# A change to a kernel

A Trainium2 kernel in Tile. Each change is traced through the code before it is run; then its result is given, and at the end why.

## The inputs

From the reference program:

~~~python
D_MODEL = 1024
BATCH = 1
SEQ = 1024
DEPTH = 1
GRID_W = 64
CTX_LEN = 256
RET_HEADS = 4
RET_DK = 128
RET_DV = 128
RET_CHUNK = 128
GLA_HEADS = 4
GLA_DK = 64
GLA_DV = 128
GLA_RANK = 16
GLA_TAU = 16.0
GLA_CHUNK = 64
RET_WIDTH = RET_HEADS * RET_DV
GLA_WIDTH = GLA_HEADS * GLA_DV
D_MIX = RET_WIDTH + GLA_WIDTH
D_FF = 2816
N_MOD = 9
ROPE_BASE = 10000.0
EPS = 1e-6
IN_WIDTHS = (RET_HEADS * RET_DK, RET_HEADS * RET_DK, RET_WIDTH, RET_WIDTH,
             GLA_HEADS * GLA_DK, GLA_HEADS * GLA_DK, GLA_WIDTH, GLA_WIDTH, GLA_RANK, GLA_RANK)
IN_COLS = sum(IN_WIDTHS)
IN_SPLITS = tuple(int(v) for v in np.cumsum(IN_WIDTHS)[:-1])
kernel_name = "hybrid_retention_gla_macaron_dit"
~~~

The reference program's inputs, by name, type and shape:

~~~text
x: float32 [1, 1024, 1024]
c: float32 [1, 1024]
ctx: float32 [1, 256, 1024]
c_ctx: float32 [1024]
ada_w: float32 [1, 1024, 9216]
ada_b: float32 [1, 9216]
norm1_w: float32 [1, 1024]
ffn1_w1: float32 [1, 1024, 2816]
ffn1_w3: float32 [1, 1024, 2816]
ffn1_w2: float32 [1, 2816, 1024]
norm2_w: float32 [1, 1024]
w_in: float32 [1, 1024, 3616]
ret_decay_f: float32 [1, 4]
ret_decay_b: float32 [1, 4]
ret_norm_w: float32 [1, 512]
gla_gate_w_f: float32 [1, 16, 256]
gla_gate_b_f: float32 [1, 256]
gla_gate_w_b: float32 [1, 16, 256]
gla_gate_b_b: float32 [1, 256]
gla_norm_w: float32 [1, 512]
w_out: float32 [1, 1024, 1024]
norm3_w: float32 [1, 1024]
ffn2_w1: float32 [1, 1024, 2816]
ffn2_w3: float32 [1, 1024, 2816]
ffn2_w2: float32 [1, 2816, 1024]
final_norm_w: float32 [1024]
~~~

## The kernel

This version passes the check below. Parts that the changes do not touch are left out, as marked.

~~~python
from contextlib import ExitStack
import numpy as np
import concourse.bass as bass
import concourse.tile as tile
from concourse import mybir
from concourse._compat import with_exitstack
F32 = mybir.dt.float32
F32R = mybir.dt.float32r
AF = mybir.ActivationFunctionType
ALU = mybir.AluOpType
PSUM = bass.MemoryType.PSUM
P = 128
D = 1024
KD = D // P
DFF = 2816
NF = DFF // P
LAT = 1024
CTX = 256
EPS = 1e-6
TGS = ((0, 512), (512, 512), (1024, 256))
ALLTG = (0, 1, 2)
LATTG = (0, 1)
class Trunk:
    def __init__(self, ctx, tc, I, out):
        self.tc, self.nc, self.I, self.out = tc, tc.nc, I, out
        self.ctx = ctx
        self.uid = 0
        self.cp = ctx.enter_context(tc.tile_pool(name="cp", bufs=1))
        self.hp = ctx.enter_context(tc.tile_pool(name="hp", bufs=1))
        self.mixd = self.nc.dram_tensor("mixd", (D, LAT), F32, kind="Internal").ap()
        self.xd = self.nc.dram_tensor("xd", (D, LAT), F32, kind="Internal").ap()
        for n, s in (("cgk", (256, CTX)), ("crk", (512, CTX)), ("cgv", (CTX, 512)), ("crv", (CTX, 512)), ("s0g", (4, P, P)),
                     ("s0r", (4, P, 2, P))):
            setattr(self, n, self.nc.dram_tensor(n, s, F32, kind="Internal").ap())
    def n(self, base):
        self.uid += 1
        return f"{base}_{self.uid}"
    def tile(self, pool, shape, dtype, tag, bufs=1):
        return pool.tile(shape, dtype, tag=tag, name=self.n(tag), bufs=bufs)
    def split(self, src, hi, lo, eng=None):
        nc = self.nc
        nc.scalar.activation(hi, src, AF.Copy)
        (eng or nc.vector).tensor_tensor(out=lo, in0=src, in1=hi.bitcast(F32), op=ALU.subtract)
    def load_w(self, src, pool=None, eng=None):
        nc = self.nc
        wc, nraw, nw = self.ring
        n = src.shape[1]
        raw = self.tile(self.wp, [P, wc], F32, "raw", nraw)[:, :n]
        hi = self.tile(pool or self.wp, [P, wc], F32R, "whi", 1 if pool else nw)[:, :n]
        lo = self.tile(pool or self.wp, [P, wc], F32R, "wlo", 1 if pool else nw)[:, :n]
        with self.tc.high_priority(offset=0 if eng else WPRI):
            nc.sync.dma_start(raw, src)
            self.split(raw, hi, lo, eng)
        return hi, lo
    def mm3(self, ps, wa, xa, start, stop):
        nc = self.nc
        nc.tensor.matmul(ps, wa[0], xa[0], start=start, stop=False)
        nc.tensor.matmul(ps, wa[0], xa[1], start=False, stop=False)
        nc.tensor.matmul(ps, wa[1], xa[0], start=False, stop=stop)
    def consts(self):
        nc, I, cp = self.nc, self.I, self.cp
        self.ones = self.tile(cp, [P, P], F32, "ones")
        nc.vector.memset(self.ones, 1.0)
        self.mhalf = self.tile(cp, [P, 8], F32, "mhalf")
        nc.vector.memset(self.mhalf, -0.5)
        self.ident = self.tile(cp, [P, P], F32, "ident")
        nc.sync.dma_start(self.ident, I["ident"])
        self.cols = self.tile(cp, [P, I["cols"].shape[1]], F32, "cols")
        nc.sync.dma_start(self.cols, I["cols"])
    def cond(self):
        self.mod = [self.tile(self.cp, [P, 72], F32, "modl"), self.tile(self.cp, [P, 40], F32, "modc")]
        self.cs = [self.cond_row("c"), self.cond_row("c_ctx")]
    def cond_row(self, name):
        nc = self.nc
        t = self.tile(self.dp, [P, D], F32, "cond" + name)
        nc.sync.dma_start(t[0:1], self.I[name])
        for o in (0, 512):
            ps = self.psB()
            nc.tensor.matmul(ps, self.ones[0:1, :], t[0:1, o:o + 512], start=True, stop=True)
            nc.scalar.activation(t[:, o:o + 512], ps, AF.Silu)
        return t
    def mod_col(self, j, ctxs, pool=None):
        nc = self.nc
        hs = []
        for o in (0, 512):
            t = self.tile(self.dp, [P, 512], F32, "ada", 3) if pool is None else self.tile(pool, [P, 512], F32, "ada", 5)
            nc.sync.dma_start(t, self.I["adaT"][j, :, o:o + 512])
            hs.append(t)
        w = {1: "norm1_w", 4: "norm2_w", 7: "norm3_w"}.get(j // 8)
        for s in ctxs:
            m = self.mod[s][:, j:j + 1]
            for i, t in enumerate(hs):
                junk = self.tile(self.dp, [P, 512], mybir.dt.bfloat16, "junk", 1)
                nc.vector.tensor_tensor_reduce(out=junk, in0=t, in1=self.cs[s][:, 512 * i:512 * i + 512], scale=1.0,
                                               scalar=m if i else self.col("ada_b")[:, j:j + 1],
                                               op0=ALU.mult, op1=ALU.add, accum_out=m)
            if w:
                nc.vector.tensor_scalar(out=m, in0=m, scalar1=1.0, scalar2=self.col(w)[:, j % 8:j % 8 + 1],
                                        op0=ALU.add, op1=ALU.mult)
            elif j // 8 in (2, 8):
                nc.vector.tensor_scalar(out=m, in0=m, scalar1=0.5, scalar2=None, op0=ALU.mult)
    def mcol(self, m, s=0):
        return self.mod[s][:, 8 * m:8 * m + 8]
    def col(self, name):
        o, n = COLS[name]
        return self.cols[:, o:o + n]
    def scr(self, pool, tag, bufs=2):
        if self.small:
            return self.tile(pool, [P, CTX], F32, {"nacc": "ghi2", "nrb": "ghi2"}.get(tag, "glo2"), 2)
        return self.tile(pool, [P, 512], F32, tag, bufs)
    def rstd(self, xk, n, pool):
        nc = self.nc
        nb = n // P
        acc = self.scr(pool, "nacc", 1)
        for k in range(KD):
            if k == 0:
                nc.scalar.activation(acc[:, :n], xk[k], AF.Square)
            else:
                sq = self.scr(pool, "nsq")
                nc.scalar.activation(sq[:, :n], xk[k], AF.Square)
                nc.vector.tensor_tensor(out=acc[:, :n], in0=acc[:, :n], in1=sq[:, :n], op=ALU.add)
        ps = self.psN()
        for b in range(nb):
            nc.tensor.matmul(ps[:, b:b + 1], acc[:, b * P:(b + 1) * P], self.ones[:, 0:1], start=True, stop=True)
        r = self.tile(pool, [P, 8], F32, "nr", 2)
        nc.vector.tensor_scalar(out=r[:, :nb], in0=ps[:, :nb], scalar1=1.0 / D, scalar2=EPS, op0=ALU.mult, op1=ALU.add)
        nc.gpsimd.tensor_tensor(out=r[:, :nb], in0=r[:, :nb], in1=self.mhalf[:, :nb], op=ALU.pow)
        pr = self.psN()
        for b in range(nb):
            dg = self.tile(pool, [P, P], F32, "ndiag", 1 if self.small else 2)
            nc.vector.tensor_scalar(out=dg, in0=self.ident, scalar1=r[:, b:b + 1], scalar2=None, op0=ALU.mult)
            nc.tensor.matmul(pr[:, b * P:(b + 1) * P], self.ones, dg, start=True, stop=True)
        rb = self.scr(pool, "nrb")
        nc.scalar.copy(rb[:, :n], pr[:, :n])
        return rb[:, :n]
    def norm_k(self, tg, k, a, b, rb, pool):
        nc = self.nc
        n = TGS[tg][1]
        t = self.scr(pool, "nt")[:, :n]
        hi, lo = self.h[tg][k]
        nc.vector.scalar_tensor_tensor(out=t, in0=self.x[tg][k], scalar=a[:, k:k + 1], in1=rb, op0=ALU.mult, op1=ALU.mult)
        nc.scalar.activation(hi, t, AF.Identity, bias=b[:, k:k + 1])
        nc.vector.scalar_tensor_tensor(out=lo, in0=t, scalar=b[:, k:k + 1], in1=hi.bitcast(F32), op0=ALU.add,
                                       op1=ALU.subtract)
    def norm_mod(self, tg, a, b, pool):
        rb = self.rstd(self.x[tg], TGS[tg][1], pool)
        for k in range(KD):
            self.norm_k(tg, k, a, b, rb, pool)
    def alloc_h(self, tgs, pool):
        for tg in tgs:
            n = TGS[tg][1]
            self.h[tg] = [(self.tile(pool, [P, n], F32R, f"hh{tg}{k}"), self.tile(pool, [P, n], F32R, f"hl{tg}{k}"))
                          for k in range(KD)]
    def ffn(self, w1, w3, w2, gates, tgs, last, pool, ws, first, between=None, done=None, after=None):
        nc, I = self.nc, self.I
        g = {}
        def s1(ps, tg):
            n = TGS[tg][1]
            s = self.tile(pool, [P, 512], F32, "silu", 3)
            nc.scalar.activation(s[:, :n], ps[:, :n], AF.Silu)
            return s
        def s3(ps, s, f, tg):
            n = TGS[tg][1]
            nc.vector.tensor_tensor(out=s[:, :n], in0=s[:, :n], in1=ps[:, :n], op=ALU.mult)
            hi = self.tile(pool, [P, n], F32R, f"ghi{tg}", 2)
            lo = self.tile(pool, [P, n], F32R, f"glo{tg}", 2)
            self.split(s[:, :n], hi, lo)
            g[f, tg] = (hi, lo)
        def Y(fs, order, after=None):
            w = [self.load_w(I[w2][f]) for f in fs]
            for tg, o, n in order:
                for m in range(KD):
                    ps = self.psB()
                    for i, f in enumerate(fs):
                        self.mm3(ps[:, :n], [t[:, m * P:(m + 1) * P] for t in w[i]], [t[:, o:o + n] for t in g[f, tg]],
                                 i == 0, i == len(fs) - 1)
                    x = self.x[tg][m][:, o:o + n]
                    nc.vector.scalar_tensor_tensor(out=x, in0=ps[:, :n], scalar=gates[int(tg == 2)][:, m:m + 1],
                                                   in1=x, op0=ALU.mult, op1=ALU.add)
                if after:
                    after(tg, o, n)
        def H(w, tg):
            ps = self.psB() if tg == 2 else self.psA()
            self.proj(w, tg, ps)
            return ps
        def pair(f, tgs):
            w = self.load_w(I[w1][f])
            ss = {tg: s1(H(w, tg), tg) for tg in tgs}
            w = self.load_w(I[w3][f])
            for tg in tgs:
                s3(H(w, tg), ss[tg], f, tg)
        rng = lambda tgs: [(tg, 0, TGS[tg][1]) for tg in tgs]
        for tg in first:
            n = TGS[tg][1]
            pss = [self.psA() for _ in range(4)]
            for k in range(KD):
                for i in range(4):
                    self.mm3(pss[i][:, :n], self.wslice(ws[i], k), self.h[tg][k], k == 0, k == KD - 1)
            for f in range(2):
                s3(pss[2 * f + 1], s1(pss[2 * f], tg), f, tg)
        prev, cur = (0, 1), first
        for f in range(2, NF, 2):
            w = self.load_w(I[w1][f])
            ss = {tg: s1(H(w, tg), tg) for tg in cur}
            if f > 2 and prev:
                Y(prev, rng(cur))
            w = self.load_w(I[w3][f])
            for tg in cur:
                s3(H(w, tg), ss[tg], f, tg)
            if between:
                between(f)
            if f == 2:
                Y(prev, rng(cur))
            pair(f + 1, cur)
            prev = (f, f + 1)
            if f == 2 and cur != tgs:
                rest = [tg for tg in tgs if tg not in cur]
                Y(prev, rng(cur))
                for q in ((0, 1), (2, 3)):
                    for e in q:
                        pair(e, rest)
                    Y(q, rng(rest))
                prev, cur = None, tgs
        if done:
            done()
        Y(prev, last, after)
    def first_w(self, w1, w3, pool, eng=None):
        I = self.I
        return [self.load_w(I[n][f], pool if (n, f) == (w3, 1) else None, eng) for f in range(2) for n in (w1, w3)]
    def load_x(self, pools, tgs):
        nc, I = self.nc, self.I
        for tg in tgs:
            o, n = TGS[tg]
            self.x[tg] = []
            for k in range(KD):
                t = self.tile(pools[tg], [P, n], F32, f"x{tg}{k}")
                src = I["xT"][k * P:(k + 1) * P, o:o + n] if tg < 2 else I["ctxT"][k * P:(k + 1) * P, :]
                nc.sync.dma_start(t, src)
                self.x[tg].append(t)
    def pe_order(self):
        return self.tc.manual_schedule(engines={mybir.EngineType.PE})
    def lg_setup(self):
        nc, I, cp = self.nc, self.I, self.cp2
        x = self.tile(cp, [P, 8], F32, "lgx")
        nc.sync.dma_start(x, I["decay"].broadcast_to([P, 8]))
        e = self.tile(cp, [P, 8], F32, "lge")
        nc.vector.memset(e, float(np.e))
        u = self.tile(cp, [P, 8], F32, "lgu")
        nc.vector.tensor_scalar(out=u, in0=x, scalar1=-1.0, scalar2=None, op0=ALU.mult)
        nc.vector.tensor_tensor(out=u, in0=u, in1=x, op=ALU.min)
        nc.gpsimd.tensor_tensor(out=u, in0=e, in1=u, op=ALU.pow)
        t = self.tile(cp, [P, 8], F32, "lgt")
        nc.vector.tensor_scalar(out=t, in0=u, scalar1=2.0, scalar2=None, op0=ALU.add)
        nc.vector.reciprocal(t, t)
        nc.vector.tensor_tensor(out=u, in0=u, in1=t, op=ALU.mult)
        nc.vector.tensor_tensor(out=t, in0=u, in1=u, op=ALU.mult)
        nc.vector.tensor_scalar(out=e, in0=t, scalar1=1.0 / 19, scalar2=1.0 / 17, op0=ALU.mult, op1=ALU.add)
        for m in (15, 13, 11, 9, 7, 5, 3, 1):
            nc.vector.tensor_tensor(out=e, in0=e, in1=t, op=ALU.mult)
            nc.vector.tensor_scalar(out=e, in0=e, scalar1=1.0 / m, scalar2=None, op0=ALU.add)
        nc.vector.tensor_tensor(out=e, in0=e, in1=u, op=ALU.mult)
        nc.vector.tensor_scalar(out=x, in0=x, scalar1=0.0, scalar2=None, op0=ALU.min)
        nc.vector.scalar_tensor_tensor(out=x, in0=e, scalar=-2.0, in1=x, op0=ALU.mult, op1=ALU.add)
        self.lg = x
        self.kd = {}
        for i, (nm, s, pos) in enumerate((("f", 0, 2), ("f0", 0, 3), ("b", 4, 0), ("b1", 4, 1))):
            t = self.tile(cp, [P, 4], F32, "kd" + nm)
# ... lines 268 to 271 left out
        self.cdec = self.tile(cp, [P, 8], F32, "cdec")
        nc.scalar.activation(self.cdec, x, AF.Exp, scale=float(P))
    def mix_setup(self):
        nc, I, cp = self.nc, self.I, self.cp2
        self.tab = self.tile(cp, [P, POSC + 4], F32, "tab")
        nc.sync.dma_start(self.tab, I["tab"])
        self.lg_setup()
        self.wg = self.tile(cp, [64, 4 * P], F32, "wg")
        nc.vector.memset(self.wg, 0.0)
        wv = self.wg.rearrange("r (h d) -> r h d", h=4)
        for o in (0, 32):
            nc.sync.dma_start(wv[o:o + 16, :, 0:64], I["wgf"].rearrange("r (h d) -> r h d", h=4))
            nc.sync.dma_start(wv[o + 16:o + 32, :, 64:128], I["wgb"].rearrange("r (h d) -> r h d", h=4))
        self.p89Tc = self.tile(cp, [32, CTX], F32, "p89Tc")
        self.p89T = {}
    def masks(self, pool):
        nc = self.nc
        self.msk = {}
        for i, h in enumerate((2, 4, 8, 16)):
            t = self.tile(pool, [P, P], F32, "mskf", 1)
            nc.sync.dma_start(t, self.I["lvlmask"][i])
            m = self.tile(pool, [P, P], mybir.dt.uint8, f"msk{h}")
# ... lines 294 to 296 left out
        for h in (1, 2, 4, 8, 16):
            self.zq[h] = [self.tile(pool, [P, 512], F32, f"z{n}{h}") for n in "qk"]
            for t in self.zq[h]:
                nc.gpsimd.memset(t, 0.0)
    def wslice(self, w, k):
        return [t[:, k * P:(k + 1) * P] for t in w]
    def proj(self, w, tg, ps, ks=tuple(range(KD))):
        n = TGS[tg][1]
        for k in ks:
            self.mm3(ps[:, :n], self.wslice(w, k), self.h[tg][k], k == ks[0], k == ks[-1])
    def load_v(self, pr, gla):
        if gla and pr == 0:
            src, per, width = self.I["wgv0"], 4, 288
        else:
            src, per, width = (self.I["wgv1"] if gla else self.I["wrv"][pr]), 4, 256
        ws = [self.load_w(src[i]) for i in range(src.shape[0])]
        return lambda k: [t[:, (k % per) * width:(k % per + 1) * width] for t in ws[k // per]], width
    def proj_v(self, pr, gla, tgs, vt, pool, dst=None):
        nc = self.nc
        wk, width = self.load_v(pr, gla)
        for tg in tgs:
            n = TGS[tg][1]
            if width > 256:
                pT = self.psB()
            for c in range(n // P):
                ps = self.psA()
                for k in range(KD):
                    hh = [t[:, c * P:(c + 1) * P] for t in self.h[tg][k]]
                    self.mm3(ps[:, :width], hh, wk(k), k == 0, k == KD - 1)
                if dst is None:
                    nc.scalar.copy(vt[:, 4 * tg + c, :], ps[:, :256])
                else:
                    t = self.tile(pool, [P, 256], F32, "ce", 4)
                    nc.scalar.copy(t, ps[:, :256])
                    nc.sync.dma_start(dst[c * P:(c + 1) * P, pr * 256:(pr + 1) * 256], t)
                if width > 256:
                    r = self.tile(pool, [P, 32], F32, "p89", 2)
                    nc.scalar.copy(r, ps[:, 256:288])
                    nc.tensor.transpose(pT[:32, c * P:(c + 1) * P], r, self.ident)
            if width > 256:
                if tg == 2:
                    nc.scalar.copy(self.p89Tc, pT[:32, :n])
                else:
                    if tg == 0:
                        t = self.tile(pool, [64, n], F32, "p89T", 1)
                    self.p89T[tg] = t[32 * tg:32 * tg + 32]
                    nc.scalar.copy(self.p89T[tg], pT[:32, :n])
    def psA(self):
        return self.tile(self.pp, [P, 512], F32, "psa", 4)
    def psB(self):
        return self.tile(self.pp, [P, 512], F32, "psb", 4)
    def dup(self, dst, src, u, n):
        nc = self.nc
        s = src[64 * u:64 * u + 64, :n]
        nc.sync.dma_start(dst[0:64, :n], s)
        nc.sync.dma_start(dst[64:128, :n], s)
    def gates(self, h, p89T, n, pool, step, X, wo=0):
        nc = self.nc
        zp = self.psB()
        nc.tensor.matmul(zp[:, :n], self.wg[wo:wo + 32, h * P:(h + 1) * P], p89T, start=True, stop=True)
        bias = self.col("gla_b")[:, h:h + 1]
        a, gm = self.t2(pool), self.t2(pool)
        nc.scalar.activation(a[:, :n], zp[:, :n], AF.Abs, bias=bias)
        nc.vector.tensor_scalar(out=gm[:, :n], in0=zp[:, :n], scalar1=bias, scalar2=0.0, op0=ALU.add, op1=ALU.min)
        nc.scalar.activation(a[:, :n], a[:, :n], AF.Exp, scale=-1.0)
        nc.scalar.activation(a[:, :n], a[:, :n], AF.Ln, bias=1.0)
        nc.vector.tensor_tensor(out=gm[:, :n], in0=gm[:, :n], in1=a[:, :n], op=ALU.subtract)
        for o in range(0, n, P):
            nc.vector.tensor_tensor_scan(X[:, o:o + P], self.ones, gm[:, o:o + P], X[:, o - 1:o] if o % step else 0.0,
                                         ALU.mult, ALU.add)
        return gm
    def ctx_gla(self, h, pool):
# ... lines 369 to 375 left out
        X, E = self.t2(pool)[:, :n], self.t2(pool)[:, :n]
        gm = self.gates(h, self.p89Tc, n, pool, CTX, X)
        T = self.tile(pool, [P, 1], F32, "cT", 2)
# ... lines 379 to 388 left out
        ps = self.psB()
# ... lines 390 to 409 left out
        ps = self.psB()
# ... lines 411 to 415 left out
    def ctx_k(self, pool):
        nc, I = self.nc, self.I
        def feat(src, dst):
            w = self.load_w(src)
            ps = self.psB()
            self.proj(w, 2, ps)
            t = self.tile(pool, [P, 512], F32, "silu", 3)
            nc.scalar.copy(t[:, :CTX], ps[:, :CTX])
            nc.sync.dma_start(dst, t[:, :CTX])
        for pr in range(2):
            feat(I["wgk"][pr], self.cgk[pr * P:(pr + 1) * P])
        for h in range(4):
            feat(I["wrk"][h], self.crk[h * P:(h + 1) * P])
    def ctx_v(self, pool):
        for pr in range(2):
            self.proj_v(pr, True, (2,), None, pool, self.cgv)
        for pr in range(2):
            self.proj_v(pr, False, (2,), None, pool, self.crv)
    def t2(self, pool):
        return self.tile(pool, [P, 512], F32, "t2", NT2)
    def gate_proj(self, wsrc, pool):
        nc = self.nc
        w = self.load_w(wsrc)
        out = []
        for tg in LATTG:
            ps = self.psA()
            self.proj(w, tg, ps)
            t = self.tile(pool, [P, 512], F32, "sg", 4)
            nc.scalar.activation(t, ps, AF.Silu)
            out.append(t)
        return out
    def finish(self, on, tg, wcol, sg, hb, pool):
# ... lines 448 to 451 left out
        if sg is None:
            t = self.tile(pool, [P, 512], F32, "qk", 8)
# ... lines 454 to 459 left out
    def pow_half(self, r, ss, scale):
        nc = self.nc
        n = r.shape[1]
        nc.vector.tensor_scalar(out=r, in0=ss, scalar1=scale, scalar2=EPS, op0=ALU.mult, op1=ALU.add)
        nc.gpsimd.tensor_tensor(out=r, in0=r, in1=self.mhalf[:, :n], op=ALU.pow)
    def gla_proj_pair(self, pr, pool):
        nc, I = self.nc, self.I
        vt = self.tile(pool, [P, 8, 256], F32, "vt", 2)
        self.proj_v(pr, True, LATTG, vt, pool)
        qk = []
        for nm in ("wgq", "wgk"):
            w = self.load_w(I[nm][pr])
            for tg in LATTG:
                ps = self.psA()
                self.proj(w, tg, ps)
                t = self.tile(pool, [P, 512], F32, "qk", 8)
# ... lines 476 to 478 left out
    def ret_proj(self, h, pool):
        nc, I = self.nc, self.I
        out = {}
        ws = [self.load_w(I[nm][h]) for nm in ("wrq", "wrk")]
        for tg in LATTG:
            rope = self.tile(pool, [P, 2, 512], F32, "rope", 1)
            nc.sync.dma_start(rope, I["rope"][:, :, tg * 512:(tg + 1) * 512])
            for i in range(2):
                ps = self.psA()
                self.proj(ws[i], tg, ps)
                raw = self.tile(pool, [P, 512], F32, "rq", 1)
                nc.scalar.activation(raw, ps, AF.Copy, scale=1.0 if i else float(P) ** -0.5)
                sw = self.tile(pool, [P, 512], F32, "rs", 1)
                for a in range(4):
                    nc.sync.dma_start(sw[32 * a:32 * a + 32], raw[32 * (a ^ 1):32 * (a ^ 1) + 32])
                t = self.tile(pool, [P, 512], F32, "qk", 8)
# ... lines 495 to 499 left out
    def gla_gates(self, h, tg, pool):
        nc = self.nc
        L = self.tile(pool, [P, 512], F32, "L", 2)
# ... lines 503 to 512 left out
        src, o, n = g, 0, 256
# ... lines 514 to 520 left out
    def gla_mix(self, h, vt, qp, kp, sg, pool):
# ... lines 522 to 525 left out
        A, B, g, L, sc, big = {}, {}, {}, {}, {}, {}
        us = slice(64 * u, 64 * u + 64)
        for tg in LATTG:
            A[tg], B[tg] = self.tile(pool, [P, 512], F32, f"A{tg}"), self.tile(pool, [P, 512], F32, f"B{tg}")
# ... lines 530 to 532 left out
        for hs in (1, 2, 4, 8, 16, 32, 64):
            blk = lambda t: t.rearrange("p (n t) -> p n t", t=2 * hs)
            lo, hi = slice(0, hs), slice(hs, 2 * hs)
            for tg in LATTG:
                a, bb = A[tg], B[tg]
                if hs <= 16:
# ... lines 539 to 554 left out
                    elif hs == 1:
                        sc[tg] = self.tile(pool, [P, 512], F32, "sc", 2)
# ... lines 557 to 574 left out
        S = self.tile(pool, [P, 16, P], F32, "S", 1)
# ... lines 576 to 578 left out
        for tg in LATTG:
# ... lines 580 to 594 left out
        U = lambda sl, c: psU[c // 4][sl, (c % 4) * P:(c % 4 + 1) * P]
# ... lines 596 to 600 left out
        for tg in LATTG:
# ... lines 602 to 609 left out
            ss = self.tile(pool, [P, 4], F32, "ss", 2)
            nc.vector.tensor_reduce(out=ss, in_=c3(sq), axis=mybir.AxisListType.X, op=ALU.add)
            r = self.tile(pool, [P, 4], F32, "rr", 2)
# ... lines 613 to 618 left out
    def ret_mix(self, h, vt, q, k, sg, pool):
# ... lines 620 to 622 left out
        dec = self.tile(pool, [P, 4, P], F32, "dec", 1)
# ... lines 624 to 629 left out
        S = self.tile(pool, [P, 16, P], F32, "S", 1).rearrange("p (d c) e -> p d c e", d=2)
# ... lines 631 to 633 left out
        for tg in LATTG:
# ... lines 635 to 640 left out
        for d, tg in ((0, 0), (1, 1), (0, 1), (1, 0)):
# ... lines 642 to 656 left out
        for tg in LATTG:
# ... lines 658 to 677 left out
            st = self.tile(pool, [P, 4, 6], F32, "bst", 2)
            mv = self.tile(pool, [P, 4, 2], F32, "bmv", 2)
# ... lines 680 to 683 left out
            r = self.tile(pool, [P, 4], F32, "rr", 2)
# ... lines 685 to 691 left out
    def lat_phase(self, pool):
        nc, I = self.nc, self.I
        self.masks(pool)
        self.late = {}
        gp, rv = {}, {}
        def gla_in(pr):
            gp[pr] = self.gla_proj_pair(pr, pool)
        def gla(h):
            sg = self.gate_proj(I["wgg"][h], pool)
            self.gla_mix(h, *gp[h // 2], sg, pool)
        def ret_in(pr):
            rv[pr] = self.tile(pool, [P, 8, 256], F32, "vt", 2)
            self.proj_v(pr, False, LATTG, rv[pr], pool)
        def ret(h, gate=True):
            q, k = self.ret_proj(h, pool)
            sg = self.gate_proj(I["wrg"][h], pool) if gate else None
            self.ret_mix(h, rv[h // 2], q, k, sg, pool)
        gla_in(0)
        for h in range(4):
            self.ctx_gla(h, pool)
        for h in range(4):
            self.ctx_ret(h, pool)
        gla(0)
        ret_in(0)
        ret(0)
        gla(1)
        ret(1)
        gla_in(1)
        gla(2)
        gla(3)
        ret_in(1)
        ret(2, False)
        ret(3, False)
        self.late_sg = {h: self.gate_proj(I["wrg"][h], pool) for h in (2, 3)}
    def dump(self, tiles):
        for tg in LATTG:
            o, n = TGS[tg]
            for k in range(KD):
                self.nc.sync.dma_start(self.out[k * P:(k + 1) * P, o:o + n], tiles[tg][k])
    def mixed_in(self, pool):
        nc = self.nc
        for tg in LATTG:
            for k in KORD:
                if (k, tg) in self.late:
                    raw = self.late[k, tg]
                    nc.vector.tensor_tensor(out=raw, in0=raw, in1=self.late_sg[k][tg], op=ALU.mult)
                else:
                    raw = self.tile(self.wp, [P, self.ring[0]], F32, "raw", self.ring[1])[:, :512]
                    nc.sync.dma_start(raw, self.mixd[k * P:(k + 1) * P, tg * 512:(tg + 1) * 512])
                self.split(raw, *self.h[tg][k])
    def mixed_out(self, gcol, after):
        nc, I = self.nc, self.I
        for tg in LATTG:
            for m in range(KD):
                w = self.load_w(I["wo"][m])
                ps = self.psA()
                self.proj(w, tg, ps, KORD)
                x = self.x[tg][m]
                nc.vector.scalar_tensor_tensor(out=x, in0=ps, scalar=gcol[:, m:m + 1], in1=x, op0=ALU.mult, op1=ALU.add)
            after(tg)
    def final(self, tg, o, n, pool):
        nc = self.nc
        xs = [t[:, o:o + n] for t in self.x[tg]]
        rb = self.rstd(xs, n, pool)
        c = tg * 512 + o
        for k in range(KD):
            t = self.tile(pool, [P, 512], F32, "no", 8)
            nc.vector.scalar_tensor_tensor(out=t[:, :n], in0=xs[k], scalar=self.col("final_norm_w")[:, k:k + 1],
                                           in1=rb, op0=ALU.mult, op1=ALU.mult)
            nc.sync.dma_start(self.out[k * P:(k + 1) * P, c:c + n], t[:, :n])
    def run(self, stop=None):
        nc, tc = self.nc, self.tc
        S = {}
        def opn(name, side="left"):
            S[name] = tc.tile_pool(name=name, bufs=1, reuse_waits="tile", side=side)
            return S[name].__enter__()
        def cls(name):
            S[name].__exit__(None, None, None)
        self.small = False
        self.pp = self.ctx.enter_context(self.tc.tile_pool(name="pp", bufs=1, space=PSUM, reuse_waits="tile"))
        self.wp, self.ring = opn("wp"), (D, 3, 3)
        self.consts()
        self.x, self.h = {}, {}
        hc, xc, xp = opn("hc", "right"), opn("xc", "right"), opn("xp", "right")
        self.dp = opn("dp", "right")
        f1 = opn("f1w")
        n1 = opn("n1")
        self.psN = self.psB
        self.load_x((xp, xp, xc), (0,))
        self.cond()
        self.alloc_h((0, 1), self.hp)
        self.alloc_h((2,), hc)
        rb = self.rstd(self.x[0], 512, n1)
        for k in range(KD):
            self.mod_col(8 + k, (0,), n1)
            self.mod_col(k, (0,), n1)
            self.norm_k(0, k, self.mcol(1), self.mcol(0), rb, n1)
            if k == 0:
                ws = self.first_w("w11", "w13", f1, nc.gpsimd)
        self.load_x((xp, xp, xc), (1, 2))
        self.norm_mod(1, self.mcol(1), self.mcol(0), n1)
        cls("n1")
        f1 = opn("f1")
        todo = [(8 * m + k, (0,)) for m in (2,) for k in range(KD)]
        todo += [(8 * m + k, (1,)) for k in range(KD) for m in (1, 0)]
        todo += [(16 + k, (1,)) for k in range(KD)]
        todo += [(8 * m + k, (0, 1) if m < 5 else (0,)) for m in (4, 3, 5, 7, 6, 8) for k in range(KD)]
        todo.reverse()
        def between(f):
            for _ in range(32 if f == 2 else 6):
                if todo:
                    with tc.high_priority(offset=-LOWPRI):
                        self.mod_col(*todo.pop())
            if f == 2:
                self.small = True
                self.psN = self.psB
                self.norm_mod(2, self.mcol(1, 1), self.mcol(0, 1), f1)
                self.psN = self.psA
                self.small = False
        def done():
            cls("dp")
            self.n2 = opn("n2")
        def after(tg, o, n):
            s = int(tg == 2)
            self.alloc_h((tg,), hc if s else self.hp)
            if tg == 1:
                self.ctx_k(f1)
            self.norm_mod(tg, self.mcol(4, s), self.mcol(3, s), self.n2)
            for k in range(KD if not s else 0):
                c = TGS[tg][0]
                nc.sync.dma_start(self.xd[k * P:(k + 1) * P, c:c + n], self.x[tg][k])
        self.psN = self.psA
        last = [(2, 0, 256), (0, 0, 512), (1, 0, 512)]
        self.ffn("w11", "w13", "w12", [self.mcol(2, 0), self.mcol(2, 1)], ALLTG, last, f1, ws, LATTG, between, done,
                 after)
        cls("n2"), cls("f1"), cls("f1w"), cls("wp"), cls("xp"), cls("xc")
        self.wp, self.ring = opn("wp"), (1152, 2, 2)
        self.cp2 = opn("cp2")
        self.mix_setup()
        mc = opn("mc")
        self.ctx_v(mc)
        cls("mc"), cls("hc")
        mx = opn("mx")
        self.lat_phase(mx)
        self.alloc_h((0, 1), self.hp)
        self.mixed_in(mx)
        cls("mx"), cls("cp2"), cls("wp")
        self.wp, self.ring = opn("wp"), (D, 3, 3)
        xp = opn("xp")
        self.x = {}
        for tg in LATTG:
            o, n = TGS[tg]
            self.x[tg] = [self.tile(xp, [P, n], F32, f"x{tg}{k}") for k in range(KD)]
            for k in range(KD):
                nc.sync.dma_start(self.x[tg][k], self.xd[k * P:(k + 1) * P, o:o + n])
        n3 = opn("n3")
        self.psN = self.psB
        self.mixed_out(self.mcol(5), lambda tg: (self.alloc_h((tg,), self.hp),
                                                 self.norm_mod(tg, self.mcol(7), self.mcol(6), n3)))
        f2w = opn("f2w")
        ws = self.first_w("w21", "w23", f2w)
        f2 = opn("f2")
        self.psN = self.psA
        last = [(0, 0, 512), (1, 0, 256), (1, 256, 256)]
        self.ffn("w21", "w23", "w22", [self.mcol(8)], LATTG, last, f2, ws, LATTG,
                 after=lambda tg, o, n: self.final(tg, o, n, n3))
        cls("f2"), cls("f2w"), cls("n3"), cls("xp"), cls("wp")
NT2 = 5
POSC = 6 * P
WPRI = 200
LOWPRI = 600
KORD = (0, 4, 1, 5, 6, 7, 2, 3)
COLS = {}
_o = 0
for _n, _w in (("ada_b", 72), ("norm1_w", 8), ("norm2_w", 8), ("norm3_w", 8), ("final_norm_w", 8),
               ("ret_norm_w", 4), ("gla_norm_w", 4), ("gla_b", 4)):
    COLS[_n] = (_o, _w)
    _o += _w
@with_exitstack
def trunk(ctx, tc, I, out, stop=None):
    Trunk(ctx, tc, I, out).run(stop)
def layout(inputs):
    g = {k: np.ascontiguousarray(v) for k, v in inputs.items()}
    c = np.ascontiguousarray
    A = {}
    A["xT"] = c(g["x"][0].T)
    A["ctxT"] = c(g["ctx"][0].T)
    A["c"] = c(g["c"].reshape(1, D))
    A["c_ctx"] = c(g["c_ctx"].reshape(1, D))
    A["adaT"] = c(g["ada_w"][0].T).reshape(72, P, D)
    def cols(v):
        return v.reshape(-1, P).T
    bf, bb = (g[f"gla_gate_b_{d}"][0].reshape(4, 64) for d in "fb")
    g["gla_b"] = np.concatenate([bf, bb], axis=1)
    A["cols"] = c(np.concatenate([cols(g[n].reshape(-1)) for n in COLS], axis=1))
    for i in (1, 2):
        for j in (1, 3):
            w = g[f"ffn{i}_w{j}"][0].reshape(KD, P, NF, P).transpose(2, 1, 0, 3)
            A[f"w{i}{j}"] = c(w).reshape(NF, P, D)
        A[f"w{i}2"] = g[f"ffn{i}_w2"][0].reshape(NF, P, D)
    w = g["w_in"][0]
    parts = np.split(w, np.cumsum([512] * 4 + [256] * 2 + [512] * 2), axis=1)
    def chunks(m):
        return c(m.reshape(KD, P, -1, P).transpose(2, 1, 0, 3)).reshape(-1, P, D)
    for nm, i in (("wrq", 0), ("wrk", 1), ("wrg", 3), ("wgq", 4), ("wgk", 5), ("wgg", 7)):
        A[nm] = chunks(parts[i])
    def vpack(m, per):
        kk = -(-KD // per)
        m = m.reshape(KD, P, m.shape[1])
        m = np.concatenate([m, np.zeros((kk * per - KD,) + m.shape[1:], m.dtype)], axis=0)
        m = m.reshape(kk, per, P, -1).transpose(0, 2, 1, 3).reshape(kk, P, -1)
        return c(m)
    A["wrv"] = np.stack([vpack(parts[2][:, i * 256:(i + 1) * 256], 4) for i in range(2)])
    A["wgv0"] = vpack(np.concatenate([parts[6][:, :256], parts[8]], axis=1), 4)
    A["wgv1"] = vpack(parts[6][:, 256:], 4)
    A["wo"] = chunks(g["w_out"][0])
    A["wgf"], A["wgb"] = g["gla_gate_w_f"][0], g["gla_gate_w_b"][0]
    A["decay"] = c(np.concatenate([g["ret_decay_f"][0], g["ret_decay_b"][0]])).reshape(1, 8)
    j, i = np.arange(P)[:, None], np.arange(P)[None, :]
    full = np.ones((P, 1))
    A["tab"] = c(np.concatenate([np.maximum(i - j, 0), np.maximum(j - i, 0), full * (i + 1), full * (P - i),
                                 i >= j, j >= i, j, j + P, P - 1 - j, 2 * P - 1 - j], axis=1).astype(np.float32))
    lv = [(i // (2 * h) == j // (2 * h)) & (i // h != j // h) for h in (2, 4, 8)] + [i // 16 != j // 16]
    A["lvlmask"] = c(np.stack(lv).astype(np.float32))
    tok = np.arange(LAT)
    d = np.arange(P)
    fr = (10000.0 ** (-np.arange(32) / 32)).astype(np.float32)[d % 32]
    pos = np.where(d[:, None] < 64, tok[None, :] // 64, tok[None, :] % 64).astype(np.float32)
    ang = (pos * fr[:, None]).astype(np.float64)
    sgn = np.where(d % 64 < 32, -1.0, 1.0)[:, None]
    A["rope"] = c(np.stack([np.cos(ang), np.sin(ang) * sgn], axis=1).astype(np.float32))
    A["ident"] = np.eye(P, dtype=np.float32)
    return A
def kernel(**inputs):
    import concourse.bacc as bacc
    from concourse.bass_utils import run_bass_kernel_spmd
    nc = bacc.Bacc("TRN2", target_bir_lowering=False, num_devices=1)
    arrays = layout(inputs)
    I = {k: nc.dram_tensor(f"in_{k}", v.shape, F32, kind="ExternalInput").ap() for k, v in arrays.items()}
    out = nc.dram_tensor("out_xT", (D, LAT), F32, kind="ExternalOutput").ap()
    with tile.TileContext(nc) as tc:
        trunk(tc, I, out)
    r = run_bass_kernel_spmd(nc, [{f"in_{k}": v for k, v in arrays.items()}], core_ids=[0])
    return np.ascontiguousarray(r.results[0]["out_xT"].T).reshape(1, LAT, D)
~~~

## The check

Each version is built for the chip and then run in the instruction-level simulator with its race detector on. The run must end, and the outputs must be finite and agree with the reference within bounds. A version can fail by a data race, a semaphore race, a deadlock, NaN or inf, wrong values, a read of memory that it has not written, or a refusal by the build. The simulator fills memory that was never written with NaN and refuses most reads of bytes that still belong to an earlier tile. Tile gives a tile its slot at its first write; tiles of one tag take their slots in the order in which the code first writes them, while other ready work may be reordered; a deadlock over slots is found when the kernel is built.

## Change 1, to the kernel above

~~~diff
--- before.py
+++ after.py
@@ -68,6 +68,9 @@
         self.cols = self.tile(cp, [P, I["cols"].shape[1]], F32, "cols")
         nc.sync.dma_start(self.cols, I["cols"])
     def cond(self):
+        self.ccol = self.tile(self.dp, [P, 2 * KD], F32, "ccol")
+        self.nc.sync.dma_start(self.ccol, self.I["ccol"])
+        self.nc.scalar.activation(self.ccol, self.ccol, AF.Silu)
         self.mod = [self.tile(self.cp, [P, 72], F32, "modl"), self.tile(self.cp, [P, 40], F32, "modc")]
         self.cs = [self.cond_row("c"), self.cond_row("c_ctx")]
     def cond_row(self, name):
@@ -75,10 +78,21 @@
         t = self.tile(self.dp, [P, D], F32, "cond" + name)
         nc.sync.dma_start(t[0:1], self.I[name])
         for o in (0, 512):
-            ps = self.psB()
+            ps = self.psA()
             nc.tensor.matmul(ps, self.ones[0:1, :], t[0:1, o:o + 512], start=True, stop=True)
             nc.scalar.activation(t[:, o:o + 512], ps, AF.Silu)
         return t
+    def shift_col(self, k, pool):
+        nc = self.nc
+        t = self.tile(pool, [P, D], F32, "adan", 2)
+        nc.sync.dma_start(t, self.I["adan"][k])
+        ps = self.pm[:, 2 * k:2 * k + 2]
+        with self.pe_order():
+            for i in range(KD):
+                nc.tensor.matmul(ps, t[:, i * P:(i + 1) * P], self.ccol[:, 2 * i:2 * i + 2], start=i == 0, stop=i == KD - 1)
+        for s in range(2):
+            nc.vector.tensor_tensor(out=self.mod[s][:, k:k + 1], in0=ps[:, s:s + 1], in1=self.col("ada_b")[:, k:k + 1],
+                                    op=ALU.add)
     def mod_col(self, j, ctxs, pool=None):
         nc = self.nc
         hs = []
@@ -108,7 +122,7 @@
         if self.small:
             return self.tile(pool, [P, CTX], F32, {"nacc": "ghi2", "nrb": "ghi2"}.get(tag, "glo2"), 2)
         return self.tile(pool, [P, 512], F32, tag, bufs)
-    def rstd(self, xk, n, pool):
+    def rstd(self, xk, n, pool, eng=None, one=False):
         nc = self.nc
         nb = n // P
         acc = self.scr(pool, "nacc", 1)
@@ -118,14 +132,14 @@
             else:
                 sq = self.scr(pool, "nsq")
                 nc.scalar.activation(sq[:, :n], xk[k], AF.Square)
-                nc.vector.tensor_tensor(out=acc[:, :n], in0=acc[:, :n], in1=sq[:, :n], op=ALU.add)
+                (eng or nc.vector).tensor_tensor(out=acc[:, :n], in0=acc[:, :n], in1=sq[:, :n], op=ALU.add)
         ps = self.psN()
         for b in range(nb):
             nc.tensor.matmul(ps[:, b:b + 1], acc[:, b * P:(b + 1) * P], self.ones[:, 0:1], start=True, stop=True)
         r = self.tile(pool, [P, 8], F32, "nr", 2)
         nc.vector.tensor_scalar(out=r[:, :nb], in0=ps[:, :nb], scalar1=1.0 / D, scalar2=EPS, op0=ALU.mult, op1=ALU.add)
         nc.gpsimd.tensor_tensor(out=r[:, :nb], in0=r[:, :nb], in1=self.mhalf[:, :nb], op=ALU.pow)
-        pr = self.psN()
+        pr = ps if one else self.psN()
         for b in range(nb):
             dg = self.tile(pool, [P, P], F32, "ndiag", 1 if self.small else 2)
             nc.vector.tensor_scalar(out=dg, in0=self.ident, scalar1=r[:, b:b + 1], scalar2=None, op0=ALU.mult)
@@ -151,7 +165,7 @@
             n = TGS[tg][1]
             self.h[tg] = [(self.tile(pool, [P, n], F32R, f"hh{tg}{k}"), self.tile(pool, [P, n], F32R, f"hl{tg}{k}"))
                           for k in range(KD)]
-    def ffn(self, w1, w3, w2, gates, tgs, last, pool, ws, first, between=None, done=None, after=None):
+    def ffn(self, w1, w3, w2, gates, tgs, last, pool, ws, first, between=None, done=None, after=None, prep=None):
         nc, I = self.nc, self.I
         g = {}
         def s1(ps, tg):
@@ -190,14 +204,31 @@
             for tg in tgs:
                 s3(H(w, tg), ss[tg], f, tg)
         rng = lambda tgs: [(tg, 0, TGS[tg][1]) for tg in tgs]
-        for tg in first:
-            n = TGS[tg][1]
-            pss = [self.psA() for _ in range(4)]
-            for k in range(KD):
-                for i in range(4):
-                    self.mm3(pss[i][:, :n], self.wslice(ws[i], k), self.h[tg][k], k == 0, k == KD - 1)
-            for f in range(2):
-                s3(pss[2 * f + 1], s1(pss[2 * f], tg), f, tg)
+        def first_k(pss, ids, tg, k):
+            for i in ids:
+                self.mm3(pss[i], self.wslice(ws[i], k), self.h[tg][k], k == 0, k == KD - 1)
+        pss = {0: [self.psA() for _ in range(4)]}
+        for k in range(KD + LAG):
+            if k < KD:
+                if prep:
+                    prep(0, k)
+                for kk, ids in {0: ((0, (0, 1)),), 1: ((1, (0, 1)), (0, (2, 3)), (1, (2, 3)))}.get(k, ((k, range(4)),)):
+                    first_k(pss[0], ids, 0, kk)
+            if k >= LAG:
+                if k == LAG:
+                    if prep:
+                        prep(1, -1)
+                    pss[1] = [self.psB() for _ in range(2)]
+                if prep:
+                    prep(1, k - LAG)
+                first_k(pss[1], range(2), 1, k - LAG)
+        for f in range(2):
+            s3(pss[0][2 * f + 1], s1(pss[0][2 * f], 0), f, 0)
+        pss[1] += [self.psB() for _ in range(2)]
+        for k in range(KD):
+            first_k(pss[1], (2, 3), 1, k)
+        for f in range(2):
+            s3(pss[1][2 * f + 1], s1(pss[1][2 * f], 1), f, 1)
         prev, cur = (0, 1), first
         for f in range(2, NF, 2):
             w = self.load_w(I[w1][f])
@@ -304,8 +335,10 @@
         n = TGS[tg][1]
         for k in ks:
             self.mm3(ps[:, :n], self.wslice(w, k), self.h[tg][k], k == ks[0], k == ks[-1])
-    def load_v(self, pr, gla):
-        if gla and pr == 0:
+    def load_v(self, pr, gla, tgs):
+        if gla and pr == 0 and tgs == (2,):
+            src, per, width = self.I["wgv0c"], 3, 288
+        elif gla and pr == 0:
             src, per, width = self.I["wgv0"], 4, 288
         else:
             src, per, width = (self.I["wgv1"] if gla else self.I["wrv"][pr]), 4, 256
@@ -313,7 +346,7 @@
         return lambda k: [t[:, (k % per) * width:(k % per + 1) * width] for t in ws[k // per]], width
     def proj_v(self, pr, gla, tgs, vt, pool, dst=None):
         nc = self.nc
-        wk, width = self.load_v(pr, gla)
+        wk, width = self.load_v(pr, gla, tgs)
         for tg in tgs:
             n = TGS[tg][1]
             if width > 256:
@@ -326,7 +359,7 @@
                 if dst is None:
                     nc.scalar.copy(vt[:, 4 * tg + c, :], ps[:, :256])
                 else:
-                    t = self.tile(pool, [P, 256], F32, "ce", 4)
+                    t = self.tile(pool, [P, 512], F32, "silu", 3)[:, :256]
                     nc.scalar.copy(t, ps[:, :256])
                     nc.sync.dma_start(dst[c * P:(c + 1) * P, pr * 256:(pr + 1) * 256], t)
                 if width > 256:
@@ -772,28 +805,33 @@
         self.wp, self.ring = opn("wp"), (D, 3, 3)
         self.consts()
         self.x, self.h = {}, {}
-        hc, xc, xp = opn("hc", "right"), opn("xc", "right"), opn("xp", "right")
+        xp = opn("xp", "right")
         self.dp = opn("dp", "right")
-        f1 = opn("f1w")
+        f1w = opn("f1w")
+        I = self.I
+        f1 = opn("f1")
         n1 = opn("n1")
         self.psN = self.psB
-        self.load_x((xp, xp, xc), (0,))
         self.cond()
+        self.load_x((xp, xp, None), (0,))
         self.alloc_h((0, 1), self.hp)
-        self.alloc_h((2,), hc)
-        rb = self.rstd(self.x[0], 512, n1)
-        for k in range(KD):
-            self.mod_col(8 + k, (0,), n1)
-            self.mod_col(k, (0,), n1)
-            self.norm_k(0, k, self.mcol(1), self.mcol(0), rb, n1)
-            if k == 0:
-                ws = self.first_w("w11", "w13", f1, nc.gpsimd)
-        self.load_x((xp, xp, xc), (1, 2))
-        self.norm_mod(1, self.mcol(1), self.mcol(0), n1)
-        cls("n1")
-        f1 = opn("f1")
+        rb = {0: self.rstd(self.x[0], 512, n1, one=True)}
+        self.pm = self.psB()
+        ws = []
+        def prep(tg, k):
+            if k < 0:
+                rb[1] = self.rstd(self.x[1], 512, n1, nc.gpsimd, True)
+                return
+            if tg == 0:
+                self.mod_col(8 + k, (0,))
+                self.shift_col(k, n1)
+            self.norm_k(tg, k, self.mcol(1), self.mcol(0), rb[tg], n1)
+            if tg == 0 and k < 2:
+                ws.extend(self.load_w(I[n][k], f1w if (n, k) == ("w13", 1) else None, nc.gpsimd) for n in ("w11", "w13"))
+            if tg == 0 and k == 1:
+                self.load_x((xp, xp, None), (1,))
         todo = [(8 * m + k, (0,)) for m in (2,) for k in range(KD)]
-        todo += [(8 * m + k, (1,)) for k in range(KD) for m in (1, 0)]
+        todo += [(8 + k, (1,)) for k in range(KD)]
         todo += [(16 + k, (1,)) for k in range(KD)]
         todo += [(8 * m + k, (0, 1) if m < 5 else (0,)) for m in (4, 3, 5, 7, 6, 8) for k in range(KD)]
         todo.reverse()
@@ -803,6 +841,10 @@
                     with tc.high_priority(offset=-LOWPRI):
                         self.mod_col(*todo.pop())
             if f == 2:
+                cls("n1")
+                self.hc = opn("hc")
+                self.load_x((None, None, self.hc), (2,))
+                self.alloc_h((2,), self.hc)
                 self.small = True
                 self.psN = self.psB
                 self.norm_mod(2, self.mcol(1, 1), self.mcol(0, 1), f1)
@@ -810,10 +852,10 @@
                 self.small = False
         def done():
             cls("dp")
-            self.n2 = opn("n2")
+            self.n2 = opn("n2", "right")
         def after(tg, o, n):
             s = int(tg == 2)
-            self.alloc_h((tg,), hc if s else self.hp)
+            self.alloc_h((tg,), self.hc if s else self.hp)
             if tg == 1:
                 self.ctx_k(f1)
             self.norm_mod(tg, self.mcol(4, s), self.mcol(3, s), self.n2)
@@ -823,19 +865,18 @@
         self.psN = self.psA
         last = [(2, 0, 256), (0, 0, 512), (1, 0, 512)]
         self.ffn("w11", "w13", "w12", [self.mcol(2, 0), self.mcol(2, 1)], ALLTG, last, f1, ws, LATTG, between, done,
-                 after)
-        cls("n2"), cls("f1"), cls("f1w"), cls("wp"), cls("xp"), cls("xc")
+                 after, prep)
+        cls("n2"), cls("xp")
+        self.cp2 = opn("cp2", "right")
+        self.mix_setup()
+        self.ctx_v(f1)
+        cls("hc"), cls("f1"), cls("f1w"), cls("wp")
         self.wp, self.ring = opn("wp"), (1152, 2, 2)
-        self.cp2 = opn("cp2")
-        self.mix_setup()
-        mc = opn("mc")
-        self.ctx_v(mc)
-        cls("mc"), cls("hc")
         mx = opn("mx")
         self.lat_phase(mx)
         self.alloc_h((0, 1), self.hp)
         self.mixed_in(mx)
-        cls("mx"), cls("cp2"), cls("wp")
+        cls("mx"), cls("wp"), cls("cp2")
         self.wp, self.ring = opn("wp"), (D, 3, 3)
         xp = opn("xp")
         self.x = {}
@@ -860,6 +901,7 @@
 POSC = 6 * P
 WPRI = 200
 LOWPRI = 600
+LAG = 3
 KORD = (0, 4, 1, 5, 6, 7, 2, 3)
 COLS = {}
 _o = 0
@@ -878,6 +920,8 @@
     A["ctxT"] = c(g["ctx"][0].T)
     A["c"] = c(g["c"].reshape(1, D))
     A["c_ctx"] = c(g["c_ctx"].reshape(1, D))
+    A["ccol"] = c(np.stack([g["c"].reshape(KD, P), g["c_ctx"].reshape(KD, P)]).transpose(2, 1, 0)).reshape(P, 2 * KD)
+    A["adan"] = c(g["ada_w"][0][:, :D].reshape(KD, P, KD, P).transpose(2, 1, 0, 3)).reshape(KD, P, D)
     A["adaT"] = c(g["ada_w"][0].T).reshape(72, P, D)
     def cols(v):
         return v.reshape(-1, P).T
@@ -903,6 +947,7 @@
         return c(m)
     A["wrv"] = np.stack([vpack(parts[2][:, i * 256:(i + 1) * 256], 4) for i in range(2)])
     A["wgv0"] = vpack(np.concatenate([parts[6][:, :256], parts[8]], axis=1), 4)
+    A["wgv0c"] = vpack(np.concatenate([parts[6][:, :256], parts[8]], axis=1), 3)
     A["wgv1"] = vpack(parts[6][:, 256:], 4)
     A["wo"] = chunks(g["w_out"][0])
     A["wgf"], A["wgb"] = g["gla_gate_w_f"][0], g["gla_gate_w_b"][0]
~~~

### Trace

1. Diff, in order.
 - `cond`: new `ccol` [128,16] in `dp`, loaded and Silu'd in place. `cond_row` takes PSUM tag psa instead of psb.
 - `shift_col`: tag `adan` (2 × 4 KiB, pool n1). It makes PE groups into `self.pm[:, 2k:2k+2]` and writes `mod[s][:, k]`.
 - `rstd`: adds `eng` and `one`; with `one`, a single PSUM tile serves both products.
 - `ffn`: adds `prep`. The first pass is now a loop of KD+LAG = 11 trips, with tg 0 on four psa tiles and tg 1 on psb tiles, two at a time.
 - `load_v`/`proj_v`: `wgv0c` (per 3, width 288) for tgs (2,). Tag `ce` becomes `silu`.
 - `run`: pools rearranged, `pm = self.psB()`, a `prep` closure, shorter `todo`, `hc` opened in `between(2)`, `n2` and `cp2` on the right, `ctx_v(f1)`.
 - Constants and layout: LAG = 3, and the arrays `ccol`, `adan`, `wgv0c`.

2. `ccol` layout: stack (2,8,128), transpose(2,1,0) gives (128,8,2), so column 2i+s holds c_s[i·128+p]. The slice `self.ccol[:, 2 * i:2 * i + 2]` matches that. `adan[k][p, i*128+m]` is `ada_w[i*128+p, k*128+m]`. With t's block as stationary, the output row m is the sum over p and i, which is shift column k·128+m. The DMA and Silu write all of `ccol` before use. The values are right.

3. Could groups in the `pm` bank spoil each other? `start` at i=0 clears the written bits of the whole 2 KiB bank, as the Trainium skill's PSUM page says, but not the data. Each column pair is finished before the next group accumulates, and within a block `pe_order` holds the eight matmuls in code order. Columns 0..15 are written before they are read. Closed.

4. `rstd` with `one=True`: `ps[:, :4]` is read into `r`, `r` feeds `dg`, and only then does the matmul write `pr[:, 0:128]` over those columns. The true dependency through `r` orders them. On GpSimd, the add of `acc` and `sq` has SBUF operands only, so it is legal.

5. Weights: `prep(0,0)` appends w11[0], w13[0], and `prep(0,1)` appends w11[1], w13[1]. Trip 0 uses ids (0,1). Trip 1 uses (0,1) at k=1, then (2,3) at kk=0 and kk=1. Every id starts at kk=0 and stops at 7. Three pairs sit in wp and the fourth in f1w. No index runs ahead.

6. Modulation columns: `between(2)` pops 32 entries: 8 of (16+k, lat), 8 of (8+k, ctx), 8 of (16+k, ctx), and 8 of m=4. `norm_mod(2, ...)` reads `mcol(1,1)`, now written, and `mcol(0,1)`, written by `shift_col`. The total is 72 entries against 32 + 9·6 = 86 pops. All are produced.

7. SBUF peak while hc is open, in bytes: cp 1984 (cols padded from 464 to 480), hp 65536, wp 36864, f1w 8192, f1 27456 (silu 6144, g tiles 16384 + 4096, nr 64, ndiag 512, p89 256), hc 24576, xp 32768, dp 15424. The sum is 212800, against 208 KiB = 212992. It fits by 192, if usable space is exactly 208 KiB; the skill gives that figure as approximate. The n1 phase has 23616 in place of 24576, so it is lower. n2 is 15424, equal to dp. Not shown to overflow.

8. Pool nesting: left is wp, f1w, f1, n1, then n1 closed and hc opened. Right is xp, dp, then n2, then cp2. Each close is last-in first-out. `wgv0c`: 3 × 288 = 864 ≤ 1024 columns and 3 loads in a ring of 3. That fits.

9. PSUM slots: which tag does the second rstd take? `prep(1,-1)` runs `rb[1] = self.rstd(self.x[1], 512, n1, nc.gpsimd, True)`, which calls `self.psN()`. The value of psN matters at that moment. `run` sets `self.psN = self.psB` before `cond`, and the first rstd (tg 0) uses it there. The unchanged line `self.psN = self.psA` then stands just before `last = [...]` and `self.ffn(...)`. `prep` is called only inside `ffn`, and `between(2)` has not yet run. So psN is psA for tg 1.

10. Tag psa has 4 slots. The four `cond_row` tiles come first and are released by their Silu. Then `pss = {0: [self.psA() for _ in range(4)]}` takes all four: ids 0,1 first written on trip 0, ids 2,3 on trip 1. At k=3 the rstd tile is the next psa tile. It needs one of the pss[0] tiles released.

11. When is one released? They need the accumulation with kk=7, hence h[0][7], written by `norm_k(0, 7)`.

12. Could the scheduler run tg 0's trips 4..7 first, while the rstd matmul waits? Those trips do not use `rb[1]`. Their scratch does share a tag: `t = self.scr(pool, "nt")` in n1 with 2 slots, used by both groups. Code order of nt tiles: (0,0), (0,1), (0,2), (0,3), (1,0), (0,4), (1,1), (0,5), and so on. Tiles of one tag get their first writes in that order.

13. The chain: nt of (1,0) is written by a VectorE op with `in1=rb`, so it needs `rb[1]`. `rb[1]` needs the rstd matmul, which needs a psa slot. The slot needs `s1(pss[0][0])`, which needs the kk=7 matmul and also kk=4, hence h[0][4]. h[0][4] needs nt of (0,4), whose first write comes after nt of (1,0). The cycle closes, whatever the queue timing. Reordering other ready work does not break it.

14. Cross-check with psb: tiles would be rstd0, pm, rstd1, pss1[0], pss1[1], where the fifth reuses rstd0's finished slot. That budget works, and the later two reuse rstd1 and pm. So only the psa binding fails. In the second ffn `prep` is None, so no rstd falls inside that loop. The PE order blocks add nothing needed to this cycle.

15. Left-out lines (gla and ret functions, `finish`, masks, part of `lg_setup`) come later and do not bear on this cycle.

16. Ranking: the slot cycle among psa, `rb[1]` and nt is certain from printed lines and is met when the build schedules the first ffn pass. The small space margin is only a possible refusal. Forecast: the build finds a deadlock over slots.

Verdict before the run: it deadlocks (chance of passing: 4 in 100).

### Result

The version deadlocked.

~~~text
DeadlockException: Deadlock detected!
Tile psa_126_432 (needed by I-433, InstMatmult from kernel.py::138) is waiting for a slot of tag 'psa' of pool 'pp' (bufs=4); all of that tag's slots are held by psa_70_205, psa_71_206, psa_72_207, psa_73_208.
Tile whi_182_775 (needed by I-778, InstActivation from kernel.py::42) is waiting for a slot of tag 'whi' of pool 'wp' (bufs=3); all of that tag's slots are held by whi_81_238, whi_84_244, whi_93_284.
Tile raw_390_1340 (needed by I-1343, InstDMACopy from kernel.py::52) is waiting for a slot of tag 'raw' of pool 'wp' (bufs=3); all of that tag's slots are held by raw_181_774, raw_188_834, raw_387_1334.
If the tiles on a line above must be live at the same time, raise bufs= for their tag or give some of them another tag.
  line 977, in kernel: with tile.TileContext(nc) as tc:
~~~

## Trying a fix

Steps 9 to 13 found it: `psa_126_432` is the `rstd` tile of `prep(1, -1)`, and `psa_70_205` to `psa_73_208` are `pss[0]`. The `whi` and `raw` lines follow behind. This `rstd` needs `psB`; `between(2)` already sets `psA` for everything later.

~~~diff
--- before.py
+++ after.py
@@ -863,5 +863,4 @@
                 c = TGS[tg][0]
                 nc.sync.dma_start(self.xd[k * P:(k + 1) * P, c:c + n], self.x[tg][k])
-        self.psN = self.psA
         last = [(2, 0, 256), (0, 0, 512), (1, 0, 512)]
         self.ffn("w11", "w13", "w12", [self.mcol(2, 0), self.mcol(2, 1)], ALLTG, last, f1, ws, LATTG, between, done,
~~~

With the early assignment gone, the second `rstd` takes a psb slot. The psb order is first `rstd`, `pm`, second `rstd`, then two `pss[1]` tiles, the second of which reuses the first `rstd` slot; the last two reuse the second `rstd` and `pm`. Four slots suffice. `between(2)` restores `psA` before `after` runs. The remaining risks are the small space margin and a fault in the rearranged pools hidden so far; a pass is likelier than not. Chance of passing: 77 in 100.

The patched version passed the check.

The run confirms that four psb slots carry the first pass; it was not made on a chip. The patch cures the fault: `prep(1, -1)` runs among tg 0's trips as the change intended, and nothing is given up. By the code, setting `self.psN = self.psB` in `prep` before that `rstd` would also serve; this was not run. The cause's "everything later" is too wide: `run` sets `self.psN = self.psB` again before `mixed_out`. No hunk was tested alone.

## Why change 1 failed

The rule comes from the stated slot behaviour: a tile gets its slot at its first write, and one tag's tiles are first written in code order. A tile asked for while all slots of its tag are held waits until one holder is released. The build deadlocks if every holder's release needs something that comes after that tile, through data or, as with `nt` here, through another tag's order of first writes. Before the change, `norm_mod(1, ...)` ran ahead of the `psA` line, on psb, before any `pss` existed.

On a chip. The build stops while the instructions are being ordered, so no program exists and nothing reaches a chip.

The trace in hindsight. The forecast was right, and by the real cause. Steps 9 and 10 decided it, steps 11 to 13 closed the cycle, and step 14's psb count holds in the patched version.

Step 3 leans on `pe_order`, whose `manual_schedule` behaviour is not printed; no run tests it alone.

Step 7 recounts to 212800 bytes, and the patched version, which keeps those pools, builds. The values from `shift_col`, `ccol` and `adan` feed its outputs, which agree with the reference within the bounds.

To carry over. When a change moves a helper that takes PSUM through a rebindable name into a loop holding open accumulators, look up the binding at the new call and count that tag's live tiles. Then check whether a shared scratch tag's code order ties the accumulators' last inputs to the waiting tile.
